# A change to a kernel

A Trainium2 kernel in raw Bass. Each change is traced through the code before it is run; then its result is given, and at the end why.

## The inputs

From the reference program:

~~~python
D_MODEL = 1024
BATCH = 1
SEQ = 256
DEPTH = 1
CHUNK = 64
CONV_W = D_MODEL // 2
CONV_K = 3
N_HEADS = 8
HEAD_DIM = 64
ATT_W = N_HEADS * HEAD_DIM
IDX_HEADS = 4
IDX_DIM = 64
IDX_TOPK = 256
IDX_SCALE = (IDX_HEADS * IDX_DIM) ** -0.5
SPLIT_SIZES = (CONV_W, CONV_W, CONV_W,
               ATT_W, ATT_W, ATT_W,
               IDX_HEADS * IDX_DIM, IDX_DIM, IDX_HEADS,
               D_MODEL, D_MODEL)
IN_W = sum(SPLIT_SIZES)
N_EXPERTS = 32
TOP_K = 4
D_FF = D_MODEL
SWIGLU_LIMIT = 7.0
SWIGLU_ALPHA = 1.702
EXPERT_BLOCK = 256
EPS = 1e-6
kernel_name = 'hybrid_conv_dsa_moe_adaln_block'
_drawn_inputs = setup_inputs
def setup_inputs(seed: int = 0) -> dict:
    key = jax.random.key(seed)
    ks = jax.random.split(key, 20)
    f32 = jnp.float32
    def dense(k, shape, fan_in):
        return jax.random.normal(k, shape, f32) * fan_in ** -0.5
    def gain(k, shape):
        return 1.0 + 0.1 * jax.random.normal(k, shape, f32)
    def bias(k, shape, s):
        return s * jax.random.normal(k, shape, f32)
    L = DEPTH
    return {
        'x': jax.random.normal(ks[0], (BATCH, SEQ, D_MODEL), f32),
        'c': jax.random.normal(ks[1], (BATCH, D_MODEL), f32),
        'w_ada': dense(ks[2], (L, D_MODEL, 6 * D_MODEL), D_MODEL),
        'b_ada': bias(ks[3], (L, 6 * D_MODEL), 0.02),
        'norm1_g': gain(ks[4], (L, D_MODEL)),
        'w_in': dense(ks[5], (L, D_MODEL, IN_W), D_MODEL),
        'conv_w': dense(ks[6], (L, CONV_K, CONV_W), CONV_K),
        'q_norm_g': gain(ks[7], (L, HEAD_DIM)),
        'k_norm_g': gain(ks[8], (L, HEAD_DIM)),
        'w_conv_out': dense(ks[9], (L, CONV_W, D_MODEL), CONV_W),
        'w_attn_out': dense(ks[10], (L, ATT_W, D_MODEL), ATT_W),
        'w_o': dense(ks[11], (L, D_MODEL, D_MODEL), D_MODEL),
        'norm2_g': gain(ks[12], (L, D_MODEL)),
        'w_router': dense(ks[13], (L, D_MODEL, N_EXPERTS), D_MODEL),
        'b_router': bias(ks[14], (L, N_EXPERTS), 0.01),
        'w_gate_up': dense(ks[15], (L, N_EXPERTS, D_MODEL, 2 * D_FF), D_MODEL),
        'b_gate_up': bias(ks[16], (L, N_EXPERTS, 2 * D_FF), 0.02),
        'w_down': dense(ks[17], (L, N_EXPERTS, D_FF, D_MODEL), D_FF),
        'b_down': bias(ks[18], (L, N_EXPERTS, D_MODEL), 0.02),
    }
def setup_inputs(seed=0):
    import zlib
    import numpy as np
    out = dict(_drawn_inputs(seed))
    spreads = {}
    factors = {'q_norm_g': 3.949, 'k_norm_g': 4.021, 'b_router': 3.2, 'b_gate_up': 8.0, 'b_down': 8.0}
    for name, (base, spread) in spreads.items():
        noise = np.random.default_rng([zlib.crc32(name.encode()), seed]).standard_normal(out[name].shape)
        drawn = base * np.exp(spread * noise) if base else spread * noise
        out[name] = __import__('jax').numpy.asarray(drawn.astype(out[name].dtype))
    for name, factor in factors.items():
        out[name] = (out[name] * factor).astype(out[name].dtype)
    return out
~~~

## The kernel

This version passes the check below. Parts that the changes do not touch are left out, as marked.

~~~python
from contextlib import ExitStack
import concourse.bass as bass
from concourse import mybir
F32 = mybir.dt.float32
BF16 = mybir.dt.bfloat16
I32 = mybir.dt.int32
U32 = mybir.dt.uint32
ALU = mybir.AluOpType
ACT = mybir.ActivationFunctionType
AX_X = mybir.AxisListType.X
P = 128
D = 1024
T = 256
NT = T // P
KC = D // P
# ... lines 16 to 25 left out
SLOTS = 64
# ... lines 27 to 32 left out
BANK = 512
RING = 9
FRONT_RING = 6
SLOT = 4096
XIN, GB, GC, Q, K, V, QI, KI, WI, GA, GBR = 0, 512, 1024, 1536, 2048, 2560, 3072, 3328, 3392, 3396, 4420
# ... lines 38 to 57 stand in the diff
        def sb(name, shape, dt=F32):
            return ctx.enter_context(nc.sbuf_tensor(name, shape, dt))
        def sem(name):
            return ctx.enter_context(nc.semaphore(name))
        ps = ctx.enter_context(nc.psum_tensor("ps", [P, 8, BANK], F32))
        ring = sb("ring", [P, RING, SLOT])
        xs = sb("xs", [P, NT, D])
        modacc = sb("modacc", [P, 2, D])
        featT = sb("featT", [P, 2048])
        work = sb("work", [P, 4096])
# ... lines 68 to 70 left out
        g2_row = sb("g2_row", [P, D])
        prod = sb("prod", [P, BANK])
        iota = sb("iota", [P, T])
        ident = sb("ident", [P, P])
        ones = sb("ones", [P, P])
        before = sb("before", [P, P], BF16)
# ... lines 77 to 80 left out
        wr = sb("wr", [P, KC, EXPERTS])
# ... lines 82 to 86 left out
        ov = ring[:, FRONT_RING:RING, :].rearrange("p s n -> p (s n)")
        xn = ov[:, 0:2048].rearrange("p (i n) -> p i n", i=NT)
        sgA = ov[:, 0:2048].rearrange("p (d t) -> p d t", t=T)
        sgB = ov[:, 2048:4096].rearrange("p (d t) -> p d t", t=T)
        q_tok = ov[:, 4096:5120].rearrange("p (i n) -> p i n", i=NT)
        k_tok = ov[:, 5120:6144].rearrange("p (i n) -> p i n", i=NT)
        v_tok = ov[:, 6144:7168].rearrange("p (i n) -> p i n", i=NT)
        yA = ov[:, 4096:5120].rearrange("p (c t) -> p c t", t=T)
        qT = ov[:, 7168:8192].rearrange("p (c t) -> p c t", t=T)
        kT = ov[:, 8192:9216].rearrange("p (c t) -> p c t", t=T)
        qiT = ov[:, 9216:9728].rearrange("p (c t) -> p c t", t=T)
        kiT = ov[:, 9728:9984]
        gains = ov[:, 9984:10112].rearrange("p (a d) -> p a d", a=2)
        xinS = ov[:, 10112:11136].rearrange("p (c t) -> p c t", t=T)
        conv_u = ov[:, 11136:12168].rearrange("p (c t) -> p c t", t=T + 2)
# ... lines 102 to 105 left out
        h2T = featT[:, :].rearrange("p (i k t) -> p i k t", i=NT, k=KC)
        relu = work[:, 0:1024].rearrange("p (b h t) -> p b h t", b=2, h=2)
        yB = work[:, 0:1024].rearrange("p (c t) -> p c t", t=T)
        score = work[:, 1024:1536].rearrange("p (i s) -> p i s", i=NT)
        am = work[:, 1536:2048].rearrange("p (i s) -> p i s", i=NT)
        sq = work[:, 2048:2560]
        lg = work[:, 2048:3072].rearrange("p (b h s) -> p b h s", b=2, h=2)
        pT = work[:, 3072:4096].rearrange("p (b h s t) -> p b h s t", b=2, h=2, s=2)
# ... lines 114 to 120 stand in the diff
        gT = prod[0:EXPERTS, 0:T]
        xg = featT[:, 0:512]
        xg_o = featT[:, 512:1024]
        glu = featT[:, 1024:1536]
        sig = featT[:, 1536:2048]
        lin = work[:, 0:512]
        act_v = work[:, 512:1024]
        actT = work[:, 1024:1536]
        y = work[:, 1536:2048]
# ... lines 130 to 135 left out
        silu_c = vec[:, 0:8]
# ... lines 137 to 141 left out
        rstd = vec[:, 42:44]
# ... lines 143 to 150 left out
        hit = prod[:, 0:256].rearrange("p (i k e) -> p i k e", i=NT, k=ROUTE)
        hit_g = prod[:, 0:256].rearrange("p (i k e) -> p i k e", i=NT, k=ROUTE)
        mask = prod[:, 256:320].rearrange("p (i e) -> p i e", i=NT)
# ... lines 154 to 159 stand in the diff
        gains_in = sem("gains_in")
        down_bias_in = sem("down_bias_in")
        gu_bias_in = sem("gu_bias_in")
        bias_steps = sem("bias_steps")
# ... lines 164 to 167 left out
        rows_out = sem("rows_out")
        sig_c_done = sem("sig_c_done")
        silu_done = sem("silu_done")
# ... lines 171 to 176 stand in the diff
        mod1_ready = sem("mod1_ready")
        hT_dve = sem("hT_dve")
        hT_act = sem("hT_act")
# ... lines 180 to 197 left out
        pv_done = sem("pv_done")
# ... lines 199 to 249 left out
        def slot(item):
            return ring[:, ITEM[item] % FRONT_RING, :]
        def wait_landed(eng, item):
            i = ITEM[item]
            eng.wait_ge(landed[i % FRONT_RING], 16 * (i // FRONT_RING + 1))
# ... lines 255 to 262 left out
        def _(sp):
            sp.dma_start(rows[0:8, :], c.rearrange("b (k p) -> (b k) p", p=P)).then_inc(rows_in, 16)
            sp.dma_start(rows[8:16, :], norm1_g.rearrange("b (k p) -> (b k) p", p=P)).then_inc(rows_in, 16)
            sp.dma_start(rows[16:28, :], conv_w.rearrange("b j (k p) -> (b j k) p", p=P)).then_inc(rows_in, 16)
            sp.dma_start(ada_bias, b_ada.rearrange("b (k n) -> (b k) n", n=BANK)).then_inc(rows_in, 16)
            sp.dma_start(xs[:], x[0].rearrange("(i p) n -> p i n", p=P)).then_inc(x_in, 16)
            for i, (kind, n) in enumerate(STREAM):
# ... lines 270 to 276 stand in the diff
                    src, m = w_ada[0, :, n * BANK:(n + 1) * BANK], BANK
                elif kind == "in":
                    at, m = IN_BLOCK[n]
                    src = w_in[0, :, at:at + m]
                elif kind == "conv_out":
                    src, m = w_conv_out[0], D
                elif kind == "attn_out":
                    src, m = w_attn_out[0], D
                else:
                    src, m = w_o[0, n * 512:(n + 1) * 512, :], D
                k = src.shape[0] // P
                sp.dma_start(ring[:, i % FRONT_RING, 0:k * m].rearrange("p (k m) -> p k m", m=m),
# ... lines 289 to 291 left out
            def load_expert(first, group):
                for q in range(6):
                    n = 6 * first + q
                    s = n % RING
# ... lines 296 to 302 stand in the diff
                        sp.wait_ge(w_used, FRONT_PE + 18 * group + n - RING + 1)
                    e = first + 3 * group
                    if q < 4:
# ... lines 306 to 310 left out
                    sp.dma_start(dst, src).then_inc(landed[s], 16)
                if first == 0:
                    sp.wait_ge(merged, 4)
            turns(sp, load_expert)
            for i in range(NT):
                sp.wait_ge(fin_ready, i + 1)
                sp.dma_start(out[0, i * P:(i + 1) * P, :], xs[:, i, :]).then_inc(out_done, 16)
            sp.wait_ge(out_done, 16 * NT)
        @block.gpsimd
        def _(pool):
            pool.memset(ident[:], 0.0).then_inc(consts, 1)
            pool.memset(ones[:], 1.0).then_inc(consts, 1)
# ... lines 323 to 330 left out
            pool.affine_select(out=before[:], in_=ones_b[:], compare_op=ALU.is_gt, fill=0.0, base=0,
                               pattern=[[1, P]], channel_multiplier=-1).then_inc(consts, 1)
            for r in range(3):
# ... lines 334 to 356 stand in the diff
                pool.tensor_tensor(h2[:, i, :], h2[:, i, :], part[0][:, i, :], ALU.subtract).then_inc(rest0, 1)
                pool.wait_ge(rest0, i + 1)
                pool.wait_ge(part1, i + 1)
                pool.wait_ge(x1_ready, 4)
                pool.tensor_tensor(part[2][:, i, :], h2[:, i, :], part[1][:, i, :], ALU.subtract)\
                    .then_inc(parts_ready, 1)
        @block.scalar
        def _(act):
            n_step = [0]
            def step(ins):
                n_step[0] += 1
                ins.then_inc(act_step, 1)
                act.wait_ge(act_step, n_step[0])
            act.wait_ge(rows_out, 1)
            act.activation(sig_c, small[:, 0:8], ACT.Sigmoid).then_inc(sig_c_done, 1)
            act.wait_ge(x_in, 16)
            for i in range(NT):
                act.activation(featT[:, 0:D], xs[:, i, :], ACT.Square, accum_out=ms[:, i:i + 1]).then_inc(sumsq1, 1)
# ... lines 375 to 380 stand in the diff
                act.activation(hT[:, k, :], ps[:, k // 2, (k % 2) * T:(k % 2 + 1) * T], ACT.Identity, bias=sh1[:, k:k + 1],
                               scale=a1[:, k:k + 1]).then_inc(hT_act, 1)
            act.dma_start(wr[:], w_router[0].rearrange("(k p) e -> p k e", p=P)).then_inc(small_in, 16)
# ... lines 384 to 387 left out
            def job_copy(name, dst, func=ACT.Copy, scale=1.0):
                j = JOB[name]
                act.wait_ge(job_done, j + 1)
                act.activation(dst, ps[:, 4 + j % 2, :], func, scale=scale).then_inc(bank_read[j % 2], 1)
            def fold(ap):
                return ap.rearrange("p c t -> p (c t)")
            job_copy("qi", fold(qiT))
            j = JOB["kiwi"]
            act.wait_ge(job_done, j + 1)
            step(act.activation(kiT, ps[:, 5, 0:T], ACT.Copy))
            act.activation(vec[:, 32:40], ps[:, 5, T:T + 8], ACT.Copy, scale=IDX_SCALE).then_inc(bank_read[1], 1)
# ... lines 399 to 414 left out
            for n, dst in enumerate((qT, qT, kT, kT)):
                act.wait_ge(qk_T, n + 1)
                act.activation(dst[:, :, (n % 2) * P:(n % 2) * P + P], ps[:, n, :].rearrange("p (c t) -> p c t", c=4),
                               ACT.Copy).then_inc(qkT_ready, 1)
# ... lines 419 to 424 left out
            def probs_T_copy(u):
                n = u // 4 + 1
                act.wait_ge(probs_T, u + 1)
                if u >= 2:
                    act.wait_ge(pv_done, u - 1)
                act.activation(pT[:, u % 2, :, 0:n, :],
                               ps[:, 6, :].rearrange("p (h s t) -> p h s t", h=2, s=2)[:, :, 0:n, :],
                               ACT.Copy).then_inc(pT_ready, 1)
            def pv_copy(u):
                i, hp = u // 4, u % 4
# ... lines 435 to 443 stand in the diff
                    job_copy(name, fold(sgA[:, 2 * n:2 * n + 2, :]), ACT.Sigmoid)
                elif name[:-1] == "gB":
                    job_copy(name, fold(sgB[:, 2 * n:2 * n + 2, :]), ACT.Sigmoid)
                elif name in ("mod4", "mod5"):
                    job_copy(name, g1_row[:, (n - 4) * BANK:(n - 3) * BANK])
                elif name in ("mod6", "mod7"):
                    job_copy(name, sh2_row[:, (n - 6) * BANK:(n - 5) * BANK])
                elif name in ("mod10", "mod11"):
                    job_copy(name, g2_row[:, n * BANK:(n + 1) * BANK])
                k = j - FIRST_UNIT_JOB
                if k >= 2 and k % 2 == 0 and k // 2 - 1 < UNITS:
                    pv_copy(k // 2 - 1)
                if k % 2 == 1 and k // 2 < UNITS:
                    probs_T_copy(k // 2)
                if k % 2 == 0 and k // 2 < UNITS:
                    softmax_exp(k // 2)
            act.wait_ge(pv_done, UNITS)
            act.dma_start(bd, b_down[0]).then_inc(down_bias_in, 16)
            def square_sum(i):
                act.wait_ge(x1_ready, 2 * i + 2)
                act.activation(h2[:, i, :], xs[:, i, :], ACT.Square, accum_out=ms[:, i:i + 1]).then_inc(sumsq2, 1)
            def root(i):
                act.wait_ge(ms2_done, i + 1)
                act.activation(rstd[:, i:i + 1], ms[:, i:i + 1], ACT.Sqrt).then_inc(std2_done, 1)
            def h2T_copy(i):
                act.wait_ge(h2_T, i + 1)
                act.wait_ge(job_done, len(JOBS))
                act.activation(h2T[:, i, 4:8, :], ps[:, 2 * i + 1, :].rearrange("p (k t) -> p k t", k=4), ACT.Copy)\
# ... lines 472 to 479 stand in the diff
            square_sum(0)
            root(0)
# ... lines 482 to 491 left out
            def evacuate_gather(sems, dst, v):
                act.wait_ge(sems[2], v)
                act.activation(dst, ps[:, AUX, :], ACT.Copy).then_inc(sems[3], 1)
            def gate_sigmoid(sems, v):
                act.wait_ge(sems[5], v)
                act.activation(sig, glu, ACT.Sigmoid, scale=ALPHA).then_inc(sems[8], 1)
            def evacuate_transposes(sems, dst, v):
                act.wait_ge(sems[10], v)
                act.activation(actT, ps[:, GLU, :], ACT.Copy).then_inc(sems[11], 1)
                act.activation(dst, ps[:, LIN, 0:T], ACT.Copy).then_inc(sems[12], 1)
# ... lines 502 to 522 left out
        def _(dve):
            n_step = [0]
            def step(ins):
# ... lines 526 to 546 stand in the diff
            dve.wait_ge(sig_c_done, 1)
            dve.wait_ge(rows_out, 1)
            dve.tensor_tensor(silu_c, small[:, 0:8], sig_c, ALU.mult).then_inc(silu_done, 1)
            dve.wait_ge(silu_done, 1)
# ... lines 551 to 561 stand in the diff
                                     op1=ALU.mult).then_inc(mod1_ready, 1)
            dve.wait_ge(mod1_ready, 1)
            dve.wait_ge(xT_done, 1)
            for k in range(4):
                dve.tensor_scalar(hT[:, k, :], ps[:, k // 2, (k % 2) * T:(k % 2 + 1) * T], a1[:, k:k + 1], sh1[:, k:k + 1], ALU.mult,
                                  ALU.add).then_inc(hT_dve, 1)
            for i in range(NT):
# ... lines 569 to 571 left out
                step(dve.tensor_scalar(s, relu[:, 0, 0, 0:w], wi[:, i, 0:1], None, ALU.mult))
                for h in range(1, IDX_HEADS):
                    ins = dve.scalar_tensor_tensor(out=s, in0=relu[:, h % 2, h // 2, 0:w], scalar=wi[:, i, h:h + 1],
                                                   in1=s, op0=ALU.mult, op1=ALU.add)
                    if h < IDX_HEADS - 1:
                        step(ins)
                ins.then_inc(score_done, 1)
                dve.wait_ge(score_done, i + 1)
                step(dve.memset(score[0:CHUNK, i, w - CHUNK:w], NEG))
                for r in range(TOPK // 8):
                    step(dve.max(top8, s))
                    step(dve.match_replace(s, top8, s, TAKEN))
                dve.tensor_scalar(am[:, i, 0:w], s, (NEG + TAKEN) / 2, UNSEEN, ALU.is_gt, ALU.mult)\
                   .then_inc(mask_ready, 1)
            for n, (name, src) in enumerate((("q0", q_tok), ("q1", q_tok), ("k0", k_tok), ("k1", k_tok))):
                j = JOB[name]
                dve.wait_ge(bank_read[j % 2], j // 2 + 1)
                step(dve.tensor_tensor(sq, src[:, n % 2, :], src[:, n % 2, :], ALU.mult))
                step(dve.tensor_reduce(hs[:, 8 * n:8 * n + 8], sq.rearrange("p (h d) -> p h d", h=HEADS), AX_X, ALU.add))
            dve.tensor_scalar(hs[:], hs[:], 1.0 / HD, EPS, ALU.mult, ALU.add).then_inc(head_ms, 1)
            dve.wait_ge(head_std, 1)
            step(dve.reciprocal(hs[:], hs[:]))
            dve.wait_ge(gains_in, 32)
            for n, src in enumerate((q_tok, q_tok, k_tok, k_tok)):
                v = src[:, n % 2, :].rearrange("p (h d) -> p h d", h=HEADS)
                step(dve.tensor_tensor(v, v, hs[:, 8 * n:8 * n + 8].unsqueeze(2).broadcast_to([P, HEADS, HD]), ALU.mult))
                dve.tensor_tensor(v, v, gains[:, n // 2, :].unsqueeze(1).broadcast_to([P, HEADS, HD]), ALU.mult)\
                   .then_inc(qk_normed, 1)
            def softmax_max(u):
# ... lines 601 to 604 left out
                dve.scalar_tensor_tensor(out=lg[:, b, :, 0:w], in0=ps[:, 2 * b:2 * b + 2, 0:w], scalar=HD ** -0.5,
                                         in1=am[:, i, 0:w].unsqueeze(1).broadcast_to([P, 2, w]), op0=ALU.mult,
                                         op1=ALU.add).then_inc(logits_read, 1)
# ... lines 608 to 610 left out
            def softmax_scale(u):
                w, b = P * (u // 4 + 1), u % 2
                dve.wait_ge(exp_done, 2 * u + 2)
                step(dve.reciprocal(row_sum[:, b, :], row_sum[:, b, :]))
                dve.tensor_tensor(lg[:, b, :, 0:w], lg[:, b, :, 0:w],
                                  row_sum[:, b, :].unsqueeze(2).broadcast_to([P, 2, w]), ALU.mult)\
                   .then_inc(probs_ready, 1)
            def conv(n):
                j = JOB[f"gc{n}"]
                dve.wait_ge(job_done, j + 1)
                jx = JOB[f"xin{n}"]
                dve.wait_ge(bank_read[jx % 2], jx // 2 + 1)
                dve.tensor_tensor(conv_u[:, 2 * n:2 * n + 2, 2:T + 2],
                                  ps[:, 4 + j % 2, :].rearrange("p (c t) -> p c t", c=2),
                                  xinS[:, 2 * n:2 * n + 2, :], ALU.mult).then_inc(bank_read[j % 2], 1)
# ... lines 626 to 628 left out
                for cc in (2 * n, 2 * n + 1):
                    step(dve.tensor_scalar(yA[:, cc, :], conv_u[:, cc, 0:T], small[:, 16 + cc:17 + cc], None, ALU.mult))
                    for tap in (1, 2):
                        step(dve.scalar_tensor_tensor(out=yA[:, cc, :], in0=conv_u[:, cc, tap:T + tap],
                                                      scalar=small[:, 16 + 4 * tap + cc:17 + 4 * tap + cc],
                                                      in1=yA[:, cc, :], op0=ALU.mult, op1=ALU.add))
            for name in JOBS[FIRST_UNIT_JOB:JOB["pa0"]]:
# ... lines 636 to 665 stand in the diff
                dve.wait_ge(job_done, j + 1)
                dve.wait_ge(bank_read[jg % 2], jg // 2 + 1)
# ... lines 668 to 673 stand in the diff
                s = sgB[:, 2 * n:2 * n + 2, :].rearrange("p c t -> p (c t)")
                m = mT[:, 2 * n:2 * n + 2, :].rearrange("p c t -> p (c t)")
                dve.wait_ge(job_done, j + 1)
                dve.wait_ge(bank_read[jg % 2], jg // 2 + 1)
                dve.tensor_tensor(s, ps[:, 4 + j % 2, :], s, ALU.mult).then_inc(bank_read[j % 2], 1)
                dve.wait_ge(bank_read[j % 2], j // 2 + 1)
                dve.tensor_tensor(m, m, s, ALU.add).then_inc(merged, 1)
            dve.wait_ge(bank_read[1], JOB["mod5"] // 2 + 1)
            def residual(n):
                i, half = n // 2, n % 2
                j = JOB[f"wo{n}"]
                cols = slice(half * BANK, (half + 1) * BANK)
# ... lines 686 to 688 left out
                dve.tensor_tensor(prod[:], ps[:, 4 + j % 2, :], g1_row[:, cols], ALU.mult).then_inc(bank_read[j % 2], 1)
                dve.wait_ge(bank_read[j % 2], j // 2 + 1)
                dve.tensor_tensor(xs[:, i, cols], xs[:, i, cols], prod[:], ALU.add).then_inc(x1_ready, 1)
            def norm2_ms(i):
                dve.wait_ge(sumsq2, i + 1)
                dve.tensor_scalar(ms[:, i:i + 1], ms[:, i:i + 1], 1.0 / D, EPS, ALU.mult, ALU.add).then_inc(ms2_done, 1)
            def norm2_rows(i):
                dve.wait_ge(std2_done, i + 1)
                step(dve.reciprocal(rstd[:, i:i + 1], rstd[:, i:i + 1]))
                step(dve.scalar_tensor_tensor(out=h2[:, i, :], in0=xs[:, i, :], scalar=rstd[:, i:i + 1], in1=a2_row[:],
                                              op0=ALU.mult, op1=ALU.mult))
                dve.tensor_tensor(h2[:, i, :], h2[:, i, :], sh2_row[:], ALU.add).then_inc(h2_ready, 1)
            def h2T_copy(i):
                dve.wait_ge(h2_T, i + 1)
                dve.wait_ge(job_done, len(JOBS))
# ... lines 704 to 706 left out
            def route(i):
                dve.wait_ge(router_done, i + 1)
                step(dve.tensor_copy(lr[:, i, :], ps[:, AUX + i, 0:EXPERTS]))
                step(dve.max(rt[:, 8 * i:8 * i + 8], lr[:, i, :]))
                dve.tensor_scalar(rt[:, 24 + i:25 + i], rt[:, 8 * i:8 * i + 1], -1.0, None, ALU.mult)\
                   .then_inc(top_ready, 1)
                step(dve.max_index(idx8[:, i, :], rt[:, 8 * i:8 * i + 8], lr[:, i, :]))
                step(dve.tensor_copy(idxf[:, i, :], idx8[:, i, 0:ROUTE]))
                step(dve.tensor_tensor(hit[:, i], iota[:, 0:EXPERTS].unsqueeze(1).broadcast_to([P, ROUTE, EXPERTS]),
                                       idxf[:, i, :].unsqueeze(2).broadcast_to([P, ROUTE, EXPERTS]), ALU.is_equal))
                step(dve.tensor_reduce(mask[:, i, :], hit[:, i].rearrange("p k e -> p e k"), AX_X, ALU.add))
# ... lines 718 to 732 left out
            step(dve.scalar_tensor_tensor(out=rank[:], in0=ps[:, GLU, 0:NT * EXPERTS].rearrange("p (i e) -> p i e", i=NT),
                                          scalar=1.0, in1=mask, op0=ALU.add, op1=ALU.mult))
            step(dve.tensor_scalar(rank[:], rank[:], -1.0, None, ALU.add))
            def build_onehot(sems, e, lo):
                for i in range(NT):
                    ins = dve.tensor_scalar(onehot[:, i, :], iota[:, lo], rank[:, i, bass.ds(e, 1)], None, ALU.is_equal)
                ins.then_inc(sems[0], 1)
            def build_scatter(sems, e, lo):
                for i in range(NT):
                    ins = dve.tensor_scalar(sg[:, i], iota[:, lo].unsqueeze(1).broadcast_to([P, 2, SLOTS]),
                                            rank[:, i, bass.ds(e, 1)], gate[:, i, bass.ds(e, 1)], ALU.is_equal, ALU.mult)
# ... lines 744 to 746 left out
            def swiglu(sems, v):
# ... lines 748 to 752 left out
                dve.scalar_tensor_tensor(out=lin, in0=lin, scalar=1.0, in1=glu, op0=ALU.add, op1=ALU.mult)\
# ... lines 754 to 756 left out
                dve.tensor_tensor(act_v, lin, sig, ALU.mult).then_inc(sems[9], 1)
# ... lines 758 to 762 left out
            step(dve.tensor_copy(counts[:], ps[0:1, GLU, NT * EXPERTS:(NT + 1) * EXPERTS]))
# ... lines 764 to 767 left out
            step(dve.reciprocal(rt[:, 26:28], rt[:, 26:28]))
            for i in range(NT):
                step(dve.tensor_scalar(rt[:, 16 + 4 * i:20 + 4 * i], rt[:, 16 + 4 * i:20 + 4 * i], rt[:, 26 + i:27 + i],
                                       None, ALU.mult))
                step(dve.tensor_tensor(hit_g[:, i], hit[:, i],
                                       rt[:, 16 + 4 * i:20 + 4 * i].unsqueeze(2).broadcast_to([P, ROUTE, EXPERTS]),
                                       ALU.mult))
                dve.tensor_reduce(gate[:, i, :], hit_g[:, i].rearrange("p k e -> p e k"), AX_X, ALU.add)\
# ... lines 776 to 779 left out
            def expert(first, group):
# ... lines 781 to 786 left out
                with dve.If(count > SLOTS):
                    with dve.Fori(1, T // SLOTS) as p:
                        with dve.If(count > p * SLOTS):
                            v = dve.snap(more) + 1
                            lo = bass.ds(p * SLOTS, SLOTS)
                            buffers_free()
                            build_onehot(more_sems, e, lo)
                            build_scatter(more_sems, e, lo)
# ... lines 795 to 810 left out
            for i in range(NT):
                for half in range(2):
                    cols = slice(half * BANK, (half + 1) * BANK)
                    step(dve.tensor_tensor(prod[:], ps[:, 2 * i + half, :], g2_row[:, cols], ALU.mult))
                    ins = dve.tensor_tensor(xs[:, i, cols], xs[:, i, cols], prod[:], ALU.add)
                    if half == 0:
                        step(ins)
# ... lines 818 to 820 left out
        def _(pe):
# ... lines 822 to 824 left out
            def feature_job(name, cols, item, src=hT, kc=KC, m=BANK):
                j = JOB[name]
                wait_bank(j)
                wait_landed(pe, item)
                w = slot(item)[:, 0:kc * m].rearrange("p (k m) -> p k m", m=m)
# ... lines 830 to 839 left out
            pe.wait_ge(xn_ready, 2)
            for k in range(KC):
                for i in range(NT):
# ... lines 843 to 855 stand in the diff
            pe.wait_ge(hT_dve, 4)
            pe.wait_ge(hT_act, 4)
            used = [0]
            block_last = {"kiwi": ("in", "idx"), "q1": ("in", "q"), "k1": ("in", "k"), "v1": ("in", "v"),
                          "xin1": ("in", "xin"), "gc1": ("in", "gc"), "gb1": ("in", "gb"), "ga1": ("in", "ga0"),
                          "ga3": ("in", "ga1"), "gB1": ("in", "gB0"), "gB3": ("in", "gB1"), "pa3": ("conv_out", 0),
                          "pb3": ("attn_out", 0)}
            def release(name):
                if name in block_last:
                    assert PE_ITEMS[used[0]] == block_last[name]
                    used[0] += 1
                    pe.wait_ge(job_done, JOB[name] + 1)
                    pe.nop().then_inc(w_used, 1)
            def job(name):
                j = JOB[name]
                bank = ps[:, 4 + j % 2, :]
                n = int(name[-1]) if name[-1].isdigit() else 0
                if name == "qi":
                    finish(feature_job(name, (0, P), item=("in", "idx"), m=GA - QI))
                elif name == "kiwi":
                    wait_bank(j)
                    w = slot(("in", "idx"))[:, 0:KC * (GA - QI)].rearrange("p (k m) -> p k m", m=GA - QI)
                    for half in range(2):
                        for k in range(KC):
                            pe.matmul(bank[64 * half:64 * half + 64, 0:T], w[:, k, KI - QI:KI - QI + 64], hT[:, k, :],
                                      start=(k == 0), stop=(k == KC - 1), skip_group_check=True)
                    for i in range(NT):
                        for k in range(KC):
                            ins = pe.matmul(bank[:, T + 4 * i:T + 4 * i + 4], hT[:, k, i * P:(i + 1) * P],
                                            w[:, k, WI - QI:WI - QI + 4], start=(k == 0), stop=(k == KC - 1),
                                            skip_group_check=True)
                    finish(ins)
                elif name[0] in "qkv":
# ... lines 889 to 891 left out
                    w = slot(item).rearrange("p (k m) -> p k m", m=BANK)
                    for k in range(KC):
                        ins = pe.matmul(bank, hT[:, k, n * P:(n + 1) * P], w[:, k, :], start=(k == 0), stop=(k == KC - 1))
                    finish(ins)
                elif name[:-1] in ("xin", "gc", "gb"):
                    finish(feature_job(name, (2 * n * P, (2 * n + 1) * P), item=("in", name[:-1])))
                elif name[:-1] in ("ga", "gB"):
                    m = n % 2
                    finish(feature_job(name, (2 * m * P, (2 * m + 1) * P), item=("in", f"{name[:-1]}{n // 2}")))
# ... lines 901 to 907 stand in the diff
                                    start=False, stop=True)
                    finish(ins)
                    if b % 2:
                        pe.wait_ge(job_done, j + 1)
                        pe.nop().then_inc(mod_summed, 1)
                elif name[:2] in ("pa", "pb"):
                    if name == "pa0":
                        pe.wait_ge(bank_read[0], JOB["gb0"] // 2 + 1)
                        pe.wait_ge(bank_read[1], JOB["gb1"] // 2 + 1)
                    if name == "pb0":
                        pe.wait_ge(yB_ready, UNITS)
                    finish(feature_job(name, (2 * n * P, (2 * n + 1) * P), src=yA if name[1] == "a" else yB, kc=4,
                                       item=("conv_out", 0) if name[1] == "a" else ("attn_out", 0), m=D))
                else:
                    i, half = n // 2, n % 2
                    wait_bank(j)
                    if n == 0:
                        pe.wait_ge(merged, 4)
                        wait_landed(pe, ("w_o", 0))
                        wait_landed(pe, ("w_o", 1))
                    for k in range(KC):
                        w = slot(("w_o", k // 4)).rearrange("p (k m) -> p k m", m=D)
                        ins = pe.matmul(bank, mT[:, k, i * P:(i + 1) * P], w[:, k % 4, half * BANK:(half + 1) * BANK],
                                        start=(k == 0), stop=(k == KC - 1))
                    finish(ins)
                release(name)
            job("qi")
            job("kiwi")
            pe.wait_ge(bank_read[0], 1)
            pe.wait_ge(bank_read[1], 1)
            for i in range(NT):
                w = P * (i + 1)
                for h in range(IDX_HEADS):
                    half = slice(64 * (h % 2), 64 * (h % 2) + 64)
                    ins = pe.matmul(ps[:, 2 * i + h % 2, (h // 2) * T:(h // 2) * T + w], qiT[half, h // 2, i * P:(i + 1) * P],
                                    kiT[half, 0:w], start=True, stop=True, skip_group_check=True)
                ins.then_inc(dots_done, 1)
            for name in ("q0", "q1", "k0", "k1", "v0", "v1"):
# ... lines 946 to 952 left out
            def logits(u):
# ... lines 954 to 959 left out
                for h in range(2):
                    half = slice(64 * h, 64 * h + 64)
                    ins = pe.matmul(ps[:, 2 * b + h, 0:w], qT[half, hp, i * P:(i + 1) * P], kT[half, hp, 0:w],
# ... lines 963 to 974 left out
            def values(u):
# ... lines 976 to 979 left out
                if u == 0:
                    pe.wait_ge(bank_read[1], JOB["v1"] // 2 + 1)
# ... lines 982 to 987 left out
                ins.then_inc(pv_done, 1)
            for name in JOBS[FIRST_UNIT_JOB:JOB["wo3"]]:
                job(name)
                k = JOB[name] - FIRST_UNIT_JOB
                if k >= 2 and k % 2 == 0 and k // 2 - 1 < UNITS:
                    values(k // 2 - 1)
                if k % 2 == 1 and k // 2 < UNITS:
                    probs_transpose(k // 2)
                if k % 2 == 0 and k // 2 < UNITS:
                    logits(k // 2)
            def turn_h2(i):
                pe.wait_ge(h2_ready, i + 1)
                for k in range(KC):
# ... lines 1001 to 1003 left out
            def router(i):
# ... lines 1005 to 1007 left out
                for k in range(KC):
                    pe.matmul(o, h2T[:, i, k, :], wr[:, k, :], start=(k == 0), stop=False)
                pe.matmul(o, ones[0:1, :], br[:], start=False, stop=True).then_inc(router_done, 1)
            turn_h2(0)
            job("wo3")
            pe.wait_ge(job_done, len(JOBS))
# ... lines 1014 to 1019 left out
            for i in range(NT):
                for half in range(2):
                    pe.matmul(ps[:, 2 * i + half, :], zeros_b[:], ones_b[0:1, 0:1].broadcast_to([1, BANK]), start=True,
# ... lines 1023 to 1034 left out
            def down_biases():
                pe.wait_ge(gT_ready, 1)
                pe.wait_ge(down_bias_in, 16)
                for i in range(NT):
                    for half in range(2):
                        pe.matmul(ps[:, 2 * i + half, :], gT[:, i * P:(i + 1) * P], bd[:, half * BANK:(half + 1) * BANK],
                                  start=False, stop=False, skip_group_check=True)
            def gather(sems, v):
                pe.wait_ge(sems[0], v)
                for k in range(KC):
# ... lines 1045 to 1055 left out
            def gate_up(sems, src, first, group, main):
                for j in range(2):
                    for bank, at in ((GLU, 0), (LIN, FF)):
                        pe.matmul(ps[64 * j:64 * j + 64, bank, :], pick_e[0:96, :],
                                  bias3[:, at + j * BANK:at + (j + 1) * BANK], start=True, stop=False,
                                  skip_group_check=True)
                for k in range(KC):
                    w = wait_sixth(first, group, k // 2) if k % 2 == 0 else w
                    for bank, at in ((GLU, 0), (LIN, FF)):
                        for j in range(2):
                            o = (k % 2) * 2 * FF + at + j * BANK
                            ins = pe.matmul(ps[64 * j:64 * j + 64, bank, :], src[:, k * SLOTS:(k + 1) * SLOTS],
                                            w[:, o:o + BANK], start=False, stop=(k == KC - 1), skip_group_check=True)
                    if main and k % 2 and k < KC - 1:
# ... lines 1070 to 1079 left out
            def down(sems, bank, first, group, main, v):
                pe.wait_ge(sems[11], v)
                for half in range(2):
                    w = wait_sixth(first, group, 4 + half).rearrange("p (k m) -> p k m", m=D)
                    for k in range(4):
                        for j in range(2):
                            ins = pe.matmul(ps[64 * j:64 * j + 64, bank, :],
                                            actT[:, k * P + half * SLOTS:k * P + (half + 1) * SLOTS],
                                            w[:, k, j * BANK:(j + 1) * BANK], start=(half == 0 and k == 0),
                                            stop=(half == 1 and k == 3), skip_group_check=True)
                    if main and half == 0:
# ... lines 1091 to 1097 left out
                        ins = pe.matmul(ps[:, 2 * i + j, :], rows_t[64 * j:64 * j + 64, i * P:(i + 1) * P],
                                        src[64 * j:64 * j + 64, :], start=False, stop=last, skip_group_check=True)
                return ins
# ... lines 1101 to 1107 stand in the diff
                e = pe.snap(first + 3 * group)
                count = pe.value_load(counts[0:1, bass.ds(e, 1)])
                def operands_ready():
# ... lines 1111 to 1143 left out
_INS = ['x', 'c', 'w_ada', 'b_ada', 'norm1_g', 'w_in', 'conv_w', 'q_norm_g', 'k_norm_g', 'w_conv_out', 'w_attn_out',
        'w_o', 'norm2_g', 'w_router', 'b_router', 'w_gate_up', 'b_gate_up', 'w_down', 'b_down']
# ... lines 1146 to 1160 left out
~~~

## The check

Each version is built for the chip and then run in the instruction-level simulator with its race detector on. The run must end, and the outputs must be finite and agree with the reference within bounds. A version can fail by a data race, a semaphore race, a deadlock, NaN or inf, wrong values, a read of memory that it has not written, or a refusal by the build. The simulator fills memory that was never written with NaN and refuses most reads of bytes that still belong to an earlier tile.

## Change 1, to the kernel above

~~~diff
--- before.py
+++ after.py
@@ -38,20 +38,25 @@
 IN_BLOCK = {"xin": (XIN, 512), "gb": (GB, 512), "gc": (GC, 512), "q": (Q, 512), "k": (K, 512), "v": (V, 512),
             "idx": (QI, GA - QI), "ga0": (GA, 512), "ga1": (GA + 512, 512), "gB0": (GBR, 512), "gB1": (GBR + 512, 512)}
 ADA = [("ada", b) for b in range(12)]
-STREAM = (ADA[0:4] + [("in", n) for n in ("idx", "q", "k", "v", "xin")] + ADA[4:6] + [("in", "gc"), ("in", "gb")]
-          + ADA[6:8] + [("in", "ga0"), ("in", "ga1")] + ADA[8:10] + [("in", "gB0"), ("in", "gB1")] + ADA[10:12]
-          + [("conv_out", 0), ("attn_out", 0), ("w_o", 0), ("w_o", 1)])
+STREAM = (ADA[0:4] + [("in", n) for n in ("idx", "q", "k", "v", "xin")]
+          + [ADA[4], ("in", "gc"), ADA[5], ("in", "gb"), ADA[6], ("in", "ga0"), ADA[7], ("in", "ga1"),
+             ADA[8], ("in", "gB0"), ADA[9], ("in", "gB1"), ADA[10], ("conv_out", 0), ADA[11], ("attn_out", 0),
+             ("w_o", 0), ("w_o", 1)])
+EARLY_K = 4
+ADA_HALF = ["xin0", "xin1", "gc0", "gc1", "gb0", "gb1", "ga0", "ga1", "ga2", "ga3", "gB0", "gB1", "gB2", "gB3"]
 ITEM = {item: i for i, item in enumerate(STREAM)}
 PE_ITEMS = [item for item in STREAM if item[0] != "ada"]
 FRONT_PE = len(PE_ITEMS)
 FRONT_USES = [len([i for i in range(len(STREAM)) if i % FRONT_RING == s]) for s in range(FRONT_RING)] \
     + [0] * (RING - FRONT_RING)
-JOBS = (["qi", "kiwi", "q0", "q1", "k0", "k1", "v0", "v1", "xin0", "xin1", "gc0", "gc1", "mod4", "mod5", "gb0", "gb1",
-         "mod6", "mod7", "ga0", "ga1", "ga2", "ga3", "mod8", "mod9", "gB0", "gB1", "gB2", "gB3", "mod10", "mod11"]
-        + [f"pa{n}" for n in range(4)] + [f"pb{n}" for n in range(4)] + [f"wo{n}" for n in range(4)])
+JOBS = (["qi", "kiwi", "q0", "q1", "k0", "k1", "v0", "v1", "xin0", "xin1", "gc0", "gc1", "gb0", "gb1", "mod4", "ga0",
+         "mod5", "ga1", "ga2", "ga3", "mod6", "gB0", "mod7", "gB1", "gB2", "gB3", "mod8", "mod9"]
+        + [f"pa{n}" for n in range(4)] + ["pb0", "mod10", "mod11", "pb1", "pb2", "pb3"] + [f"wo{n}" for n in range(4)])
 JOB = {name: i for i, name in enumerate(JOBS)}
 UNITS = 2 * 4
 FIRST_UNIT_JOB = JOB["xin0"]
+def ada_steps_of(b):
+    return EARLY_K * (b + 1) if b < 4 else EARLY_K * 4 + KC * (b - 3)
 def hybrid_block(nc, x, c, w_ada, b_ada, norm1_g, w_in, conv_w, q_norm_g, k_norm_g, w_conv_out, w_attn_out, w_o,
                  norm2_g, w_router, b_router, w_gate_up, b_gate_up, w_down, b_down, out):
     with ExitStack() as ctx:
@@ -114,7 +119,9 @@
         h2 = work[:, 0:2048].rearrange("p (i n) -> p i n", i=NT)
         bd = work[0:EXPERTS, 2048:3072]
         bias3 = work[0:96, 3072:4096].bitcast(BF16)
-        bias_raw = modacc[0:96, :, :].rearrange("p i n -> p (i n)")
+        bias_raw = ov[0:96, 0:2048]
+        bias_parts = g2_row[0:96, :].bitcast(BF16)
+        ada_rows = work[32:33, 0:2048].rearrange("p (b n) -> p b n", b=4)
         part = [modacc[:, 0, :].bitcast(BF16).rearrange("p (i n) -> p i n", i=NT),
                 modacc[:, 1, :].bitcast(BF16).rearrange("p (i n) -> p i n", i=NT),
                 g1_row[:, :].bitcast(BF16).rearrange("p (i n) -> p i n", i=NT)]
@@ -154,6 +161,9 @@
         landed = [sem(f"landed{s}") for s in range(RING)]
         w_used = sem("w_used")
         ada_steps = sem("ada_steps")
+        ada_row_done = sem("ada_row_done")
+        ada_row_out = sem("ada_row_out")
+        bias_moved = sem("bias_moved")
         x_in = sem("x_in")
         rows_in = sem("rows_in")
         small_in = sem("small_in")
@@ -171,6 +181,7 @@
         sumsq1 = sem("sumsq1")
         ms1_done = sem("ms1_done")
         std1_done = sem("std1_done")
+        rstd1_ready = sem("rstd1_ready")
         xn_ready = sem("xn_ready")
         xT_done = sem("xT_done")
         mod_summed = sem("mod_summed")
@@ -270,7 +281,9 @@
                 if i >= FRONT_RING:
                     was = STREAM[i - FRONT_RING]
                     if was[0] == "ada":
-                        sp.wait_ge(ada_steps, KC * (was[1] + 1))
+                        sp.wait_ge(ada_steps, ada_steps_of(was[1]))
+                        if was[1] < 4:
+                            sp.wait_ge(ada_row_done, was[1] + 1)
                     else:
                         sp.wait_ge(w_used, PE_ITEMS.index(was) + 1)
                 if kind == "ada":
@@ -296,7 +309,7 @@
                     if first == 0:
                         was = STREAM[max(i for i in range(len(STREAM)) if i % FRONT_RING == s)]
                         if was[0] == "ada":
-                            sp.wait_ge(ada_steps, KC * (was[1] + 1))
+                            sp.wait_ge(ada_steps, ada_steps_of(was[1]))
                         else:
                             sp.wait_ge(w_used, PE_ITEMS.index(was) + 1)
                     else:
@@ -334,23 +347,24 @@
                 pool.affine_select(out=pick[:], in_=pick[:], compare_op=ALU.not_equal, fill=1.0, base=-32 * r,
                                    pattern=[[-1, EXPERTS]], channel_multiplier=1).then_inc(consts, 1)
                 pool.wait_ge(consts, 9 + r)
-            pool.wait_ge(mod_summed, 6)
+            pool.wait_ge(xT_done, 1)
             for r in range(3):
                 pool.dma_start(bias_raw[32 * r:32 * r + 32, :], b_gate_up[0]).then_inc(gu_bias_in, 16)
             pool.wait_ge(gu_bias_in, 48)
-            pool.wait_ge(pv_done, UNITS)
             n = 0
             for r in range(3):
                 rs = slice(32 * r, 32 * r + 32)
                 for step in range(r + 1):
                     if step:
-                        pool.tensor_tensor(bias_raw[rs, :], bias_raw[rs, :], bias3[rs, :], ALU.subtract)\
+                        pool.tensor_tensor(bias_raw[rs, :], bias_raw[rs, :], bias_parts[rs, :], ALU.subtract)\
                             .then_inc(bias_steps, 1)
                         n += 1
                         pool.wait_ge(bias_steps, n)
-                    pool.tensor_copy(bias3[rs, :], bias_raw[rs, :]).then_inc(bias_steps, 1)
+                    pool.tensor_copy(bias_parts[rs, :], bias_raw[rs, :]).then_inc(bias_steps, 1)
                     n += 1
                     pool.wait_ge(bias_steps, n)
+            pool.wait_ge(pv_done, UNITS)
+            pool.tensor_copy(bias3, bias_parts).then_inc(bias_moved, 1)
             for i in range(NT):
                 pool.wait_ge(part0, i + 1)
                 pool.wait_ge(h2_T, i + 1)
@@ -375,6 +389,12 @@
                 act.wait_ge(sumsq1, i + 1)
             act.wait_ge(ms1_done, 1)
             act.activation(rstd[:, :], ms[:, :], ACT.Sqrt).then_inc(std1_done, 1)
+            act.wait_ge(rstd1_ready, 1)
+            for i in range(NT):
+                act.activation(xn[:, i, :], xs[:, i, :], ACT.Copy, scale=rstd[:, i:i + 1]).then_inc(xn_ready, 1)
+            for b in range(4):
+                act.wait_ge(ada_row_done, b + 1)
+                act.activation(ada_rows[:, b, :], ps[0:1, 4 + b % 2, :], ACT.Copy).then_inc(ada_row_out, 1)
             act.wait_ge(xT_done, 1)
             act.wait_ge(mod1_ready, 1)
             for k in range(4, KC):
@@ -435,9 +455,13 @@
                 act.wait_ge(pv_done, u + 1)
                 act.activation(yB[:, hp, i * P:(i + 1) * P], ps[:, 7, (u % 2) * P:(u % 2) * P + P], ACT.Copy)\
                    .then_inc(yB_ready, 1)
-            for name in JOBS[FIRST_UNIT_JOB:JOB["pa0"]]:
+            for name in JOBS[FIRST_UNIT_JOB:JOB["wo0"]]:
                 j = JOB[name]
                 n = int(name[-1])
+                if name == "ga0":
+                    act.wait_ge(bias_steps, 9)
+                if name == "mod10":
+                    act.wait_ge(bias_moved, 1)
                 if name[:-1] == "xin":
                     job_copy(name, fold(xinS[:, 2 * n:2 * n + 2, :]))
                 elif name[:-1] == "ga":
@@ -472,8 +496,6 @@
                    .then_inc(h2T_act, 1)
             def split(i):
                 act.wait_ge(h2_ready, i + 1)
-                if i == 0:
-                    act.wait_ge(bias_steps, 9)
                 act.activation(part[0][:, i, :], h2[:, i, :], ACT.Copy).then_inc(part0, 1)
                 act.wait_ge(rest0, i + 1)
                 act.activation(part[1][:, i, :], h2[:, i, :], ACT.Copy).then_inc(part1, 1)
@@ -526,21 +548,21 @@
                 n_step[0] += 1
                 ins.then_inc(dve_step, 1)
                 dve.wait_ge(dve_step, n_step[0])
-            def ada_pair(p):
-                if p >= 2:
-                    dve.wait_ge(mod_summed, p - 1)
-                for b in (2 * p, 2 * p + 1):
+            def ada_block(b, lo, hi):
+                if lo == 0:
+                    if b >= 4 and b % 2 == 0:
+                        dve.wait_ge(mod_summed, b // 2 - 1)
                     wait_landed(dve, ("ada", b))
-                    acc = modacc[:, p % 2, (b % 2) * BANK:(b % 2 + 1) * BANK]
-                    for k in range(KC):
-                        w = slot(("ada", b))[:, k * BANK:(k + 1) * BANK]
-                        if k == 0:
-                            ins = dve.tensor_scalar(acc, w, silu_c[:, 0:1], None, ALU.mult)
-                        else:
-                            ins = dve.scalar_tensor_tensor(out=acc, in0=w, scalar=silu_c[:, k:k + 1], in1=acc,
-                                                           op0=ALU.mult, op1=ALU.add)
-                        ins.then_inc(ada_steps, 1)
-                        dve.wait_ge(ada_steps, KC * b + k + 1)
+                acc = modacc[:, (b // 2) % 2, (b % 2) * BANK:(b % 2 + 1) * BANK]
+                for k in range(lo, hi):
+                    w = slot(("ada", b))[:, k * BANK:(k + 1) * BANK]
+                    if k == 0:
+                        ins = dve.tensor_scalar(acc, w, silu_c[:, 0:1], None, ALU.mult)
+                    else:
+                        ins = dve.scalar_tensor_tensor(out=acc, in0=w, scalar=silu_c[:, k:k + 1], in1=acc,
+                                                       op0=ALU.mult, op1=ALU.add)
+                    ins.then_inc(ada_steps, 1)
+                    dve.wait_ge(ada_steps, (ada_steps_of(b - 1) if b else 0) + k + 1)
             dve.memset(conv_u[:, :, 0:2], 0.0)
             dve.wait_ge(rows_T, 1)
             dve.tensor_copy(small[:, 0:28], ps[:, 7, 0:28]).then_inc(rows_out, 1)
@@ -551,11 +573,9 @@
             dve.wait_ge(sumsq1, 2)
             dve.tensor_scalar(ms[:, :], ms[:, :], 1.0 / D, EPS, ALU.mult, ALU.add).then_inc(ms1_done, 1)
             dve.wait_ge(std1_done, 1)
-            step(dve.reciprocal(rstd[:, :], rstd[:, :]))
-            for i in range(NT):
-                dve.tensor_scalar(xn[:, i, :], xs[:, i, :], rstd[:, i:i + 1], None, ALU.mult).then_inc(xn_ready, 1)
-            ada_pair(0)
-            ada_pair(1)
+            dve.reciprocal(rstd[:, :], rstd[:, :]).then_inc(rstd1_ready, 1)
+            for b in range(4):
+                ada_block(b, 0, EARLY_K)
             dve.wait_ge(mod_summed, 2)
             step(dve.tensor_copy(sh1, ps[:, 7, 32:40]))
             dve.scalar_tensor_tensor(out=a1, in0=ps[:, 7, 40:48], scalar=1.0, in1=small[:, 8:16], op0=ALU.add,
@@ -636,30 +656,25 @@
                 j = JOB[name]
                 n = int(name[-1])
                 bank = ps[:, 4 + j % 2, :]
-                if name == "gc0":
-                    ada_pair(2)
                 if name[:-1] == "gc":
                     conv(n)
-                if name == "gc1":
-                    ada_pair(3)
                 if name[:-1] == "gb":
                     dve.wait_ge(job_done, j + 1)
                     dve.tensor_tensor(yA[:, 2 * n:2 * n + 2, :], bank.rearrange("p (c t) -> p c t", c=2),
                                       yA[:, 2 * n:2 * n + 2, :], ALU.mult).then_inc(bank_read[j % 2], 1)
-                if name == "gb1":
-                    ada_pair(4)
                 if name in ("mod8", "mod9"):
                     a2 = a2_row[:, (n - 8) * BANK:(n - 7) * BANK]
                     dve.wait_ge(job_done, j + 1)
                     dve.wait_ge(small_in, 48)
                     dve.scalar_tensor_tensor(out=a2, in0=bank, scalar=1.0, in1=a2, op0=ALU.add, op1=ALU.mult)\
                        .then_inc(bank_read[j % 2], 1)
-                if name == "mod9":
-                    ada_pair(5)
                 k = j - FIRST_UNIT_JOB
                 if k % 2 == 0 and k // 2 < UNITS:
                     softmax_max(k // 2)
                     softmax_scale(k // 2)
+                if name in ADA_HALF:
+                    b, half = divmod(ADA_HALF.index(name), 2)
+                    ada_block(4 + b, 4 * half, 4 * half + 4)
             for n in range(4):
                 j = JOB[f"pa{n}"]
                 jg = JOB[f"ga{n}"]
@@ -668,6 +683,7 @@
                 dve.tensor_tensor(mT[:, 2 * n:2 * n + 2, :].rearrange("p c t -> p (c t)"), ps[:, 4 + j % 2, :],
                                   sgA[:, 2 * n:2 * n + 2, :].rearrange("p c t -> p (c t)"), ALU.mult)\
                    .then_inc(bank_read[j % 2], 1)
+                ada_block(11, 2 * n, 2 * n + 2)
             for n in range(4):
                 j = JOB[f"pb{n}"]
                 jg = JOB[f"gB{n}"]
@@ -843,13 +859,24 @@
                     ins = pe.transpose(ps[:, k // 2, (k % 2) * T + i * P:(k % 2) * T + (i + 1) * P],
                                        xn[:, i, k * P:(k + 1) * P], ident[:])
             ins.then_inc(xT_done, 1)
+            pe.wait_ge(silu_done, 1)
+            for b in range(4):
+                wait_landed(pe, ("ada", b))
+                if b >= 2:
+                    pe.wait_ge(ada_row_out, b - 1)
+                for k in range(EARLY_K, KC):
+                    ins = pe.matmul(ps[0:1, 4 + b % 2, :], silu_c[:, k:k + 1], slot(("ada", b))[:, k * BANK:(k + 1) * BANK],
+                                    start=(k == EARLY_K), stop=(k == KC - 1))
+                ins.then_inc(ada_row_done, 1)
             pe.wait_ge(rows_out, 1)
             for p in range(2):
-                pe.wait_ge(ada_steps, 2 * KC * (p + 1))
+                pe.wait_ge(ada_steps, ada_steps_of(2 * p + 1))
+                pe.wait_ge(ada_row_out, 2 * p + 2)
                 for k in range(KC):
                     o = ps[:, 7, 32 + 8 * p + k:33 + 8 * p + k]
                     b = 2 * p + k // 4
                     pe.matmul(o, modacc[:, p, k * P:(k + 1) * P], ones[:, 0:1], start=True, stop=False)
+                    pe.matmul(o, ada_rows[:, b, (k % 4) * P:(k % 4 + 1) * P], ones[32:33, 0:1], start=False, stop=False)
                     ins = pe.matmul(o, ada_bias[:, (k % 4) * P:(k % 4 + 1) * P], ident[32:44, 32 + b:33 + b],
                                     start=False, stop=True)
                 ins.then_inc(mod_summed, 1)
@@ -901,7 +928,7 @@
                 elif name[:3] == "mod":
                     b = int(name[3:])
                     wait_bank(j)
-                    pe.wait_ge(ada_steps, KC * (b + 1))
+                    pe.wait_ge(ada_steps, ada_steps_of(b))
                     pe.matmul(bank, ones[:], modacc[:, (b // 2) % 2, (b % 2) * BANK:(b % 2 + 1) * BANK],
                               start=True, stop=False)
                     ins = pe.matmul(bank, ident[32:44, 32 + b:33 + b].broadcast_to([12, P]), ada_bias,
@@ -1101,7 +1128,7 @@
             pe.wait_ge(parts_ready, 2)
             gather(main_sems, 1)
             pe.wait_ge(routed, 1)
-            pe.wait_ge(bias_steps, 9)
+            pe.wait_ge(bias_moved, 1)
             more = pe.alloc_register("pe_more")
             pe.reg_mov(more, 0)
             def expert(first, group):
~~~

### Trace

1. The diff, hunk by hunk.
- Constants: `STREAM` and `JOBS` reordered; `EARLY_K`, `ADA_HALF`, `ada_steps_of` added. These set ring slots and the parity of banks 4 and 5.
- Views: `bias_raw` moves from `modacc` to `ov[0:96, 0:2048]`; new `bias_parts` on `g2_row`; new `ada_rows` at `work[32:33, 0:2048]`.
- Semaphores: `ada_row_done`, `ada_row_out`, `bias_moved`, `rstd1_ready`.
- SP: slot-release waits use `ada_steps_of`, plus `ada_row_done` for b < 4.
- Pool: waits `xT_done` instead of `mod_summed` 6, splits the bias in `bias_parts`, copies to `bias3` after `pv_done`.
- ACT: makes `xn`, copies four rows out of banks 4/5, and its loop runs to `wo0` with two new waits; a wait leaves `split`.
- DVE: `ada_pair` becomes `ada_block` in pieces; `xn` leaves.
- PE: row matmuls into banks 4/5, an extra K=1 matmul, changed counts, final wait on `bias_moved`.

2. Stream. Items: 0-3 ada0-3, 4 idx, 5 q, 6 k, 7 v, 8 xin, 9 ada4, 10 gc, 11 ada5, 12 gb, 13 ada6, 14 ga0, 15 ada7, 16 ga1, 17 ada8, 18 gB0, 19 ada9, 20 gB1, 21 ada10, 22 conv_out, 23 ada11, 24 attn_out, 25-26 w_o. That is 27, each once. The `PE_ITEMS` order idx, q, k, v, xin, gc, gb, ga0, ga1, gB0, gB1, conv_out, attn_out matches the job order kiwi, q1, k1, v1, xin1, gc1, gb1, ga1, ga3, gB1, gB3, pa3, pb3, so the assert in `release` holds.

3. Jobs. qi..v1 are 0-7, xin 8-9, gc 10-11, gb 12-13, mod4 14, ga0 15, mod5 16, ga1 17, ga2 18, ga3 19, mod6 20, gB0 21, mod7 22, gB1 23, gB2 24, gB3 25, mod8 26, mod9 27, pa 28-31, pb0 32, mod10 33, mod11 34, pb1-3 35-37, wo 38-41. Total 42, one reader each: ACT for mod4-7, 10, 11, DVE for mod8, 9.

4. Counts of `ada_steps`: 4, 8, 12, 16 for b = 0..3, then 24 (b=4) up to 80 (b=11). `dve.wait_ge(ada_steps, (ada_steps_of(b - 1) if b else 0) + k + 1)` gives 1 first, 17 for b=4 k=0, 21 for b=4 k=4, 80 last. Each wait equals the increments made so far.

5. Can SP, DVE and PE form a cycle? DVE reaches b=4 after xin0 and xin1, b=5 after gc, b=6 after gb, b=7 after ga0/ga1, b=8 after ga2/ga3, b=9 after gB0/gB1, b=10 after gB2/gB3, b=11 in the four pa turns. Item 9 needs 16 steps and row 4: early. Item 13 (ada6) needs v released, and items 11-12 need q and k: all before xin0. Item 15 needs 24 steps, item 14 needs xin1. Item 17 needs 32 (gc1), item 16 gc1. Item 19 needs 40 (gb1), item 18 gb1. Item 21 needs 48 (ga1), item 20 ga1. Item 23 needs 56 (ga3), item 22 ga3. Items 24-26 need gB1, 64 steps, gB3. Each precedes its consumer in both queues.
PE mods: mod4 needs 24 (xin1), mod5 32 (gc1), mod6 40 (gb1), mod7 48 (ga1), mod8 56 (ga3), mod9 64 (gB1), mod10 72 (gB3), mod11 80 (after pa3). All come before the mod's place. No cycle here.

6. `modacc` reuse. b=8 writes half 0 and waits `mod_summed` 3, given after mod5 (k=8), while DVE is at ga2 (k=10). b=10 writes half 1 and waits 4, from mod7 (k=14), while DVE is at gB2 (k=16). b=4 and b=6 wait 1 and 2. The last reader of each half is covered.

7. Attention units. k = j - 8; unit work falls at k 0..16 and `values(7)` at k=16 (gB2). On ACT, k ≥ 18 gives k//2-1 ≥ 8, so the longer loop adds no unit. At k=4 DVE runs the softmax before `ada_block(6, 0, 4)`, so `probs_transpose(2)` at k=5 is fed. The pa and pb names match no copy branch on ACT.

8. Suspicion: `dve.wait_ge(bank_read[1], JOB["mod5"] // 2 + 1)` is unchanged, but mod5 moved from index 13 to 16, bank 4. The wait is now `bank_read[1]` ≥ 9, which means ga1, not mod5. Is `g1_row` still ordered before `residual`? The pb2 turn waits on gB2 (index 24): `bank_read[0]` ≥ 13. Both mod4 and mod5 count on `bank_read[0]` as its 8th and 9th increments, with each same-bank job held behind the previous read. So pb2's wait covers them, and mod6 and mod7 (11th, 12th) for `sh2_row`. The stale parity is harmless.

9. pa0 waits on gb0 (12, even) and gb1 (13, odd) keep their parities, counts 7 and 7. `a2_row` is written by DVE at 26 and 27; the waits of pa and pb turns (`bank_read[1]` ≥ 18 at pb1) pass those counts.

10. Row matmuls. `pe.matmul(ps[0:1, 4 + b % 2, :], silu_c[:, k:k + 1], ...)` for k 4..7 writes 512 fp32, one bank, with start at k=4. PE waits `silu_done` and the landed item. b=2 waits `ada_row_out` 1, b=3 waits 2, so bank 4 or 5 is free of ACT. Before job qi PE has waited `ada_row_out` 4. Different banks are touched while ACT reads, so no collision in the sense of the Trainium skill's PSUM page. SP frees slots 0-3 only after both 4(b+1) steps and `ada_row_done` b+1.

11. `ada_rows` on partition 32: ACT reads PSUM partition 0 and writes start 32. The K=1 matmul pairs `ada_rows[...]` with `ones[32:33, 0:1]`, both at partition 32, a legal row start as the Trainium skill's TensorE page gives it. The wait `ada_row_out` 2p+2 covers b = 2p, 2p+1. Column (k%4)·P of block b matches `modacc[:, p, k*P:]`. Sum: DVE k 0..3 plus row k 4..7 plus bias, start only on the first. The value is whole. Later users of `work[:, 0:2048]` (`relu`, `score`, `am`) follow `dots_done`, a later PE matmul, and the TensorE page has matmuls completing in order.

12. `xn` on ACT: `rstd1_ready` follows the reciprocal, ACT has already waited for `x_in`, and `xn_ready` reaches 2 for PE. The rows copied by ACT need PE past the transposes, which need only `xn`: no loop. The Copy with a per-partition scale is the function scale·in of the Trainium skill's ScalarE page.

13. Bias path. `bias_raw` lies on `xn`; Pool waits `xT_done`, after all transposes read it. Next writer is `sgA` at ga0, behind `act.wait_ge(bias_steps, 9)`; increments are 1+3+5 = 9. gB writes `ov[2048:4096]`, clear of it. `bias_parts` is 96 partitions of 2048 bf16 in 1024 fp32, all three groups written before the copy. `g2_row` is next written at mod10, behind `bias_moved`.

14. Does the `bias_moved` wait close a loop? It needs `pv_done` 8, from `values(7)` at k=16, while mod10 is k=25 on ACT; ACT's part of unit 7 ends at k=16. No. `bias3` covers `pT`, whose last PE read gives `pv_done` 8, and PE waits `bias_moved` before the experts. `bias_raw` left `modacc`, so the dropped wait in `split` is not needed: `part[0]` follows `h2_ready`, behind the wo jobs and so behind mod11.

15. Bank order near the end: mod10 (bank 5) waits for the pa3 read, mod11 (bank 4) for pb0's, pb1 for mod10's ACT copy. DVE finishes b=11 before pb0, so mod11's 80 is met. Lines holding `wait_bank` and some users of `ov` and `work` are left out; the printed users conflict nowhere.

16. Weighing: no fault found. The riskiest new access is the bias split living on `xn`/`sgA` and `g2_row`, closed by `act.wait_ge(bias_steps, 9)` and `act.wait_ge(bias_moved, 1)`; the stale mod5 wait is closed by pb2's `bank_read[0]` wait. The forecast is a pass; remaining risk sits in unseen lines and the legality of small operands.

Verdict before the run: it passes the check (chance of passing: 86 in 100).

### Result

The version passed the check.

## Why change 1 passed

A near version failed with a data race:

~~~text
PsumBankConflict: PSUM bank conflict (core 0): PE WRITE(ps) and the earlier PE WRITE(ps) both use PSUM bank 7, partitions 0-31, and nothing orders them: the earlier instruction is PE instruction #35 and engine PE is only synchronized with PE instructions through #25. PSUM collision: two Tensor Engine matmuls from different row tiles (stationary operands at SBUF partitions 0 and 32, tiling mode 32x128) write the same PSUM bank quadrant (partitions 0-127 and 0-127) without ordering. The PE array runs different row tiles of one tiling mode concurrently; on trn2 this is NRT error 1004 (PSUM_COLLISION) at 4 or more fp32 columns per matmul and silently wrong sums at 1-2 columns.
[cut]
~~~

From that version to this one:

~~~diff
--- before.py
+++ after.py
@@ -122,5 +122,5 @@
         bias_raw = ov[0:96, 0:2048]
         bias_parts = g2_row[0:96, :].bitcast(BF16)
-        ada_rows = work[0:1, 0:2048].rearrange("p (b n) -> p b n", b=4)
+        ada_rows = work[32:33, 0:2048].rearrange("p (b n) -> p b n", b=4)
         part = [modacc[:, 0, :].bitcast(BF16).rearrange("p (i n) -> p i n", i=NT),
                 modacc[:, 1, :].bitcast(BF16).rearrange("p (i n) -> p i n", i=NT),
@@ -877,5 +877,5 @@
                     b = 2 * p + k // 4
                     pe.matmul(o, modacc[:, p, k * P:(k + 1) * P], ones[:, 0:1], start=True, stop=False)
-                    pe.matmul(o, ada_rows[:, b, (k % 4) * P:(k % 4 + 1) * P], ones[0:1, 0:1], start=False, stop=False)
+                    pe.matmul(o, ada_rows[:, b, (k % 4) * P:(k % 4 + 1) * P], ones[32:33, 0:1], start=False, stop=False)
                     ins = pe.matmul(o, ada_bias[:, (k % 4) * P:(k % 4 + 1) * P], ident[32:44, 32 + b:33 + b],
                                     start=False, stop=True)
~~~

The place that could most easily break is the accumulation into `o`, columns of `ps[:, 7, ...]`, where two small-K matmuls now follow each other: the new K=1 matmul on `ada_rows` and the K=12 matmul on `ada_bias` with `ident[32:44, ...]`. The line that keeps it right is `ada_rows = work[32:33, 0:2048]`, with `ones[32:33, 0:1]`. Both stationary operands then start at partition 32, so both matmuls run in the same row tile and write bank 7 in queue order.

In the near version `ada_rows` was `work[0:1, 0:2048]` and the operand `ones[0:1, 0:1]`. The message names stationary operands at SBUF partitions 0 and 32 in tiling mode 32x128, both writing bank 7 with nothing that orders them. The lines that differ move only the K=1 matmul's two operands, and the version with them at partition 32 passed, so the pair is this K=1 matmul and an `ada_bias` matmul of the same loop.

The rule comes from the message and from the Trainium skill's PSUM page: two TensorE writes from different row tiles of one tiling mode into one bank and quadrant collide, with silently wrong sums at one or two columns. Here each matmul writes one column, so the chip would likely give wrong sums (not run). The `modacc` matmul spans 128 partitions, a different mode from the one that the message names.

The trace in hindsight. The forecast was right, but the deciding risk was not closed. Step 11 looked at the right lines and accepted partition 32 as "a legal row start"; partition 0 is one too, and that version failed. What matters is that `ada_bias` also starts at 32. Step 16 calls the bias split "the riskiest new access"; the near version's run shows the K=1 matmul into bank 7 was the closer one. Step 11's "matmuls completing in order" is used for `work` reuse and says nothing of row tiles in one bank. The counts recomputed, 27 items, 42 jobs, `ada_steps` 16, 24 and 80, `bias_steps` 9, and `bank_read[0]` 13 at pb2, all hold. The pass settles for the checker the unseen lines left open in step 15.

To carry over. When a change adds a matmul with few contraction rows to an accumulation group, compare the start partition of its stationary operand with those of the other small-K matmuls that write the same PSUM bank and quadrant; different row tiles of one tiling mode need a wait or an explicit drain between them, or the operands moved to one row tile, as here.
